# A change to a kernel

A Trainium2 kernel in raw Bass. Each change is traced through the code before it is run; then its result is given, and at the end why.

## The inputs

From the reference program:

~~~python
D_MODEL = 1024
BATCH = 1
SEQ = 256
DEPTH = 1
SSM_D_INNER = D_MODEL
SSM_HEAD_DIM = 64
SSM_HEADS = SSM_D_INNER // SSM_HEAD_DIM
SSM_GROUPS = 4
SSM_D_STATE = 128
SSM_CONV = 4
SSM_CHUNK = 128
SSM_CONV_DIM = SSM_D_INNER + 2 * SSM_GROUPS * SSM_D_STATE
SB_HEAD_DIM = 128
SB_HEADS = 4
SB_QBLK = 128
NSA_HEAD_DIM = 64
NSA_Q_HEADS = 8
NSA_KV_HEADS = 2
CMP_STRIDE = 16
CMP_LEN = 2 * CMP_STRIDE
SEL_BLOCK = 64
N_SEL = 8
WINDOW = 512
NSA_QBLK = 32
D_FF = 11 * D_MODEL // 4
FFN_CONV = 3
NORM_EPS = 1e-6
NEG = -1e30
BIG = 1e30
IN_SPLIT_SIZES = (SSM_D_INNER, SSM_CONV_DIM, SSM_HEADS, 3 * SB_HEADS * SB_HEAD_DIM,
                  NSA_Q_HEADS * NSA_HEAD_DIM, 6 * NSA_KV_HEADS * NSA_HEAD_DIM, 3 * NSA_Q_HEADS, 3 * D_MODEL)
D_IN = sum(IN_SPLIT_SIZES)
DIFF_HEADS = 4
DIFF_HEAD_DIM = 64
DIFF_WIDTH = DIFF_HEADS * 2 * DIFF_HEAD_DIM
FOX_HEADS = 8
FOX_HEAD_DIM = 64
FOX_WIDTH = FOX_HEADS * FOX_HEAD_DIM
MIX_WIDTH = DIFF_WIDTH + FOX_WIDTH
D_FF_2 = 4 * D_MODEL
def setup_inputs(seed=0):
    out = dict(first_inputs(seed))
    for name, value in second_inputs(seed + 1).items():
        if name != "x":
            out[name + "_2"] = value
    return out
def setup_inputs(seed=0):
    import zlib
    import numpy as np
    out = dict(_drawn_inputs(seed))
    spreads = {}
    factors = {'ssm_conv_b': 4.544,
     'ssm_norm': 3.914,
     'cmp_pos_k': 64.0,
     'cmp_pos_v': 30.805,
     'post_mix_norm': 2.853,
     'pre_ffn_norm': 3.006,
     'ffn_conv_b': 13.972,
     'post_ffn_norm': 13.892,
     'b_f_2': 44.312,
     'lam_q1_2': 200.0,
     'lam_k1_2': 3.288,
     'lam_q2_2': 22.4,
     'cmp_w1_k': 3.688,
     'cmp_w2_k': 3.757,
     'ln_attn_pre_2': 3.599,
     'lam_k2_2': 8.0,
     'subln_g_2': 23.929,
     'ln_attn_post_2': 15.787,
     'ln_mlp_pre_2': 5.159,
     'ln_mlp_post_2': 18.785}
    for name, (base, spread) in spreads.items():
        noise = np.random.default_rng([zlib.crc32(name.encode()), seed]).standard_normal(out[name].shape)
        drawn = base * np.exp(spread * noise) if base else spread * noise
        out[name] = __import__('jax').numpy.asarray(drawn.astype(out[name].dtype))
    for name, factor in factors.items():
        out[name] = (out[name] * factor).astype(out[name].dtype)
    return out
~~~

## The kernel

This version passes the check below. Parts that the changes do not touch are left out, as marked.

~~~python
import math
from contextlib import ExitStack
import numpy as np
import concourse.bass as bass
from concourse import mybir
F32 = mybir.dt.float32
F32R = mybir.dt.float32r
ALU = mybir.AluOpType
ACT = mybir.ActivationFunctionType
AX = mybir.AxisListType
T, D, P = 256, 1024, 128
KC = D // P
# ... lines 13 to 15 left out
SSM_H, SB_H, NSA_H, CMP_N = 16, 4, 8, 15
# ... lines 17 to 21 left out
SLOPES = [2.0 ** (-8.0 * (h + 1) / NSA_H) for h in range(NSA_H)]
UNITS = ([("sbq", i) for i in range(2)] + [("sbk", i) for i in range(2)] + [("sbv", i) for i in range(2)]
# ... lines 24 to 26 left out
U_FFN1 = len(UNITS)
U_FFN1_END = U_FFN1 + UP1 + DOWN1
UNITS2 = ([(n, i) for i in range(2) for n in ("dq", "dk", "dv")]
          + [(n, i) for i in range(2) for n in ("fq", "fk", "fv")] + [("wo2", i) for i in range(4)])
U_FFN2 = U_FFN1_END + len(UNITS2)
# ... lines 32 to 34 left out
BANK, _uses = {}, [0, 0, 0]
for _n, _name in enumerate(UNITS):
    BANK[_name] = (_n % 3, _uses[_n % 3])
    _uses[_n % 3] += 1
FFN1_BANK0 = list(_uses)
# ... lines 40 to 42 left out
    BANK[_name] = (_n % 3, _uses[_n % 3])
    _uses[_n % 3] += 1
FFN2_BANK0 = list(_uses)
# ... lines 46 to 76 left out
    for tb in range(2):
# ... lines 78 to 99 left out
def program(nc, stream, params, consts, cmpw, x_in, out):
    ctx = ExitStack()
    with ctx:
        sems = {}
        def S(name):
            if name not in sems:
                sems[name] = ctx.enter_context(nc.semaphore(name))
            return sems[name]
# ... lines 108 to 119 left out
        area = sb("area", [P, 58 * 256])
# ... lines 121 to 124 left out
        scratch = nc.dram_tensor("t5_rows", (4, P, 384), F32, kind="Internal").ap()
# ... lines 126 to 128 left out
        po = pb("po", [P, 512])
        def V(kib, *dims):
            n = int(np.prod(dims))
            o = int(kib * 256)
            ap = area[:, o:o + n]
            if len(dims) == 1:
                return ap
            names = "abcd"[:len(dims)]
            return ap.rearrange(f"p ({' '.join(names)}) -> p {' '.join(names)}",
                                **dict(zip(names[1:], dims[1:])))
# ... lines 139 to 148 left out
        def prm_(name):
            o, w = PCOLS[name]
            return prm[:, o:o + w]
# ... lines 152 to 154 left out
        ident, ones, gt, le = cst_("ident"), cst_("ones"), cst_("gt"), cst_("le")
# ... lines 156 to 158 left out
        x_tok, sq = V(0, 2, D), V(8, KC, T)
# ... lines 160 to 164 left out
        xbc = V(36, 16, T)
        xc = [V(52, 2, T), V(54, 2, T)]
        xs_tok, xdt = V(0, 2, D), V(8, 2, D)
# ... lines 168 to 170 left out
        kk, cm, vv = V(52, 2, T), V(54, 2, T), V(56, 2, T)
# ... lines 172 to 180 left out
        yT, sqy = V(20, KC, T), V(28, KC, T)
        sq_ffn = V(36, KC, T)
        fx, facc, fg, fu = V(0, 2, T), V(4, 2, T), V(8, T), V(10, 2, T)
        upd = [V(16, T), V(17, T)]
        dq, dk, dv = V(0, 4, T), V(4, 4, T), V(8, 2, 512)
        fq, fk, fv = V(12, 4, T), V(16, 4, T), V(20, 2, 512)
        t5 = V(44, 4, 384)
        sm2 = [V(30, 2, 384), V(33, 2, 384)]
        pr2 = [V(36, 2, 384), V(39, 2, 384)]
# ... lines 190 to 197 stand in the diff
        small40 = small(2, 40)
        dtx, dt_, dta = small(2, 16), small(2, 16), small(2, 16)
# ... lines 200 to 215 left out
        class Order:
            def __init__(self, eng, name):
                self.eng, self.sem, self.n = eng, S(name), 0
            def did(self, ins):
                ins.then_inc(self.sem, 1)
                self.n = self.n + 1
            def sync(self):
                self.eng.wait_ge(self.sem, self.n)
# ... lines 224 to 233 left out
        def claim(pe, region, name):
            k = USE[region].index(name)
            if k:
                pe.wait_ge(S(f"{region}_read"), k)
        def written(ins, region):
            ins.then_inc(S(f"{region}_written"), 1)
        def await_psum(eng, region, name):
            eng.wait_ge(S(f"{region}_written"), USE[region].index(name) + 1)
        def read(ins, region):
            ins.then_inc(S(f"{region}_read"), 1)
# ... lines 244 to 250 left out
        def _(sp):
# ... lines 252 to 275 left out
            out_rows = out.rearrange("b (tb p) d -> (b p) tb d", p=P)
# ... lines 277 to 279 left out
                sp.dma_start(out_rows[:, :, cols], x_tok[:, :, cols]).then_inc(S("out_stored"), 16)
# ... lines 281 to 286 stand in the diff
                    gp.wait_ge(S("acc_copied"), 4 if n == 3 else 8)
                else:
                    for i in range(4):
# ... lines 290 to 296 stand in the diff
                if i:
                    gp.wait_ge(S("conv_odd"), i)
                blk = 2 * i + 1
                for s_ in (1, 2, 3):
# ... lines 301 to 307 stand in the diff
                                           ALU.mult))
# ... lines 309 to 324 stand in the diff
                else:
                    gp.wait_ge(S("T_written"), USE["T"].index(f"seg{g - 1}") + 1)
# ... lines 327 to 332 stand in the diff
                await_value(gp, ("br", n))
                G.did(gp.tensor_tensor(m_[:, 0, :], m_[:, 0, :], m_[:, 1, :], ALU.add))
# ... lines 335 to 341 stand in the diff
                    gp.wait_ge(S("tap_product"), c * 2 + s_)
                    if s_ == 2:
                        gp.wait_ge(S("value_tap1"), c + 1)
                    gp.tensor_tensor(facc[:, 1, s_:T], facc[:, 1, s_:T], tap[:, s_ - 1, 0:T - s_], ALU.add)\
                        .then_inc(S("value_tap1" if s_ == 1 else "value_taps"), 1)
            value_taps(0)
            await_read(gp, "O", "t5")
# ... lines 349 to 361 stand in the diff
                elif j >= 2:
                    gp.wait_ge(S("S_written"), USE["S"].index(f"f{j - 2}") + 1)
# ... lines 364 to 370 stand in the diff
            def unit_ready(u):
# ... lines 372 to 402 left out
            def run_unit(name, gate=None):
                u = UIDX[name]
                b, n = BANK[name]
                unit_ready(u)
                bank_free(b, n)
                if name[0] in ("sbv", "vv", "z", "dv", "fv"):
                    unit_a(u % SLOTS, b)
                else:
# ... lines 411 to 426 stand in the diff
                written(pe.matmul(po[:, 256:512], ones, dgr[:, :, :], start=True, stop=True), "O")
            def operand_gate(n):
                def gate(k):
# ... lines 430 to 436 stand in the diff
                    bank_free(b[j][0], b[j][1])
                for k in range(KC):
                    gate(k)
                    for j in range(2):
                        slot = (u + j) % SLOTS
                        for nb in range(2):
                            mm = three_acc(pj[b[j][0]][:, nb * T:(nb + 1) * T], slot, k * 256 + nb * P, k,
# ... lines 444 to 457 stand in the diff
                return pe.matmul(o_, w_lo[:, slot, c:c + P], a_hi[:, k, :], start=False, stop=last,
                                 skip_group_check=True)
            pe.wait_ge(S("base_loaded"), 16)
            claim(pe, "S", "x")
            for tb in range(2):
                pe.wait_ge(S(f"x_loaded{tb}"), 16)
# ... lines 464 to 484 left out
            def narrow_turn(use, n):
                claim(pe, "O", use)
                await_read(pe, "O", "dt" if n == 40 else "flog")
                for tb in range(2):
                    mm = transpose(po[:, tb * 64:tb * 64 + n], narrow[0:n, tb * P:(tb + 1) * P])
                written(mm, "O")
# ... lines 491 to 497 left out
            def sb_later(p):
                claim(pe, "T", f"sb{p}")
                pe.wait_ge(S("sb_lk_ready"), p + 1)
                for hh in range(2):
                    pe.matmul(pt[:, hh, 0:256], gt, sb_lk[p][:, hh, 0:256], start=True, stop=True)
                    pe.matmul(pt[:, hh, 128:256], ones, sb_lk[p][:, hh, 256:384], start=False, stop=True,
                              skip_group_check=True)
                    mm = pe.matmul(pt[:, hh, 256:384], gt, sb_lk[p][:, hh, 256:384], start=True, stop=True)
                written(mm, "T")
            def sb_apply(p):
                claim(pe, "O", f"sb{p}")
                pe.wait_ge(S("sb_w_ready"), p + 1)
                for hh in range(2):
                    h = 2 * p + hh
# ... lines 512 to 518 stand in the diff
                run_unit(n)
            for n in (("sbq", 0), ("sbq", 1), ("sbk", 0), ("sbk", 1)):
                await_value(pe, n)
            sb_scores(0)
            run_unit(("xbc", 1))
# ... lines 524 to 530 left out
            run_unit(("xbc", 3))
            sb_apply(1)
            for i in range(4, 8):
                run_unit(("xbc", i))
# ... lines 535 to 543 stand in the diff
                for m in range(4):
                    blk = (q % 2) * 4 + m
                    mm = transpose((ps, pt)[q // 2][:, q % 2, m * P:(m + 1) * P],
                                   xbc[:, blk, (q // 2) * P:(q // 2 + 1) * P])
# ... lines 548 to 556 stand in the diff
            written(mm, "T")
            for g in range(4):
                mm = pe.matmul(ps[:, 0, g * P:(g + 1) * P], xbc[:, 8 + g, P:T], xbc[:, 12 + g, P:T],
                               start=True, stop=True)
            written(mm, "S")
# ... lines 562 to 639 left out
            def nsa_scores(r):
                j, b = r // 2, r % 2
                claim(pe, "S", f"n{r}")
                if r == 0:
                    await_value(pe, ("kk", 0))
# ... lines 645 to 701 left out
                pe.wait_ge(S("mix_hi"), k + 1)
                pe.wait_ge(S("mix_lo"), k + 1)
# ... lines 704 to 712 stand in the diff
            def block_out(nb):
                return acc[nb // 2][:, (nb % 2) * T:(nb % 2 + 1) * T]
            def down(slot, chunk, first=False):
                for kc in range(2):
                    for nb in range(8):
                        mm = three_acc(block_out(nb), slot, kc * D + nb * P, chunk + kc,
                                       first and kc == 0 and nb % 2 == 0, False)
                mm.then_inc(S("unit_done"), 1)
            def last_down(slot, chunk, n):
                for nb in range(8):
                    for kc in range(2):
# ... lines 724 to 739 stand in the diff
            def hidden_ready(n):
                pe.wait_ge(S("u_hi"), n)
                pe.wait_ge(S("u_lo"), n)
            def ffn1_step(i, odd, first=False):
                u = i * 3 + (u0 - 1)
# ... lines 745 to 755 left out
                ffn1_step(j * 2 + 2, False)
# ... lines 757 to 763 stand in the diff
            run_unit(("dv", 0))
            narrow_turn("flog_tok", 8)
            def d_scores(h):
                claim(pe, "S", f"d{h}")
                if h == 0:
                    pe.wait_ge(S("acc_copied"), 4)
                if h % 2 == 0:
                    await_value(pe, ("dq", h // 2))
                    await_value(pe, ("dk", h // 2))
# ... lines 773 to 869 left out
            def up2(u, slot, b, n, gate=None):
                unit_ready(u)
# ... lines 872 to 878 stand in the diff
                unit_ready(u)
                hidden_ready(i + (UP1 + 1))
                down(slot, chunk, first)
            def ffn2_step(i, m, q, first=False):
                up2(i * 2 + (v0 - 2), (v0 - 2 + 2 * q) % 3, q, m + FFN2_BANK0[q])
# ... lines 884 to 901 left out
        def _(act):
            A = Order(act, "act_order")
            def split(base, m=0):
# ... lines 905 to 908 left out
                act.activation(w_hi[:, slot, :], w_raw[:, slot, :], ACT.Copy).then_inc(S("w_hi_done"), 1)
            ahead_of = [0]
            def ahead(name_or_u):
                u = UIDX[name_or_u] if isinstance(name_or_u, tuple) else name_or_u
                while ahead_of[0] <= min(u + 2, N_UNITS - 1):
                    split(ahead_of[0])
                    ahead_of[0] += 1
                return u
            def token_major(name, dst):
# ... lines 918 to 920 left out
                for tb in range(2):
                    ins = act.activation(dst[:, tb, :], pj[b][:, tb * 256:(tb + 1) * 256], ACT.Copy,
                                         scale=rcol[:, tb:tb + 1])
                ins.then_inc(S(f"pj_read{b}"), 1)
            def operand(n, gname, sq_t):
                g = prm_(gname)
                for k in range(KC):
                    act.wait_ge(S("x_ready"), KC * n + k + 1)
                    act.activation(a_hi[:, k, :], xT[:, k, :], ACT.Copy, scale=g[:, k:k + 1]).then_inc(S("opnd_hi"), 1)
                    act.activation(sq_t[:, k, :], xT[:, k, :], ACT.Square).then_inc(S("sq_ready"), 1)
            def root(n):
                await_psum(act, "O", f"norm{n}")
# ... lines 933 to 945 left out
            def conv_first(i):
                ahead(("xbc", i))
                await_value(act, ("xbc", i))
                for m in range(2):
                    blk = 2 * i + m
                    act.activation(xbc[:, blk, :], xc[i % 2][:, m, :], ACT.Identity,
                                   bias=prm_("cb")[:, blk:blk + 1], scale=prm_("cw")[:, 48 + blk:49 + blk])\
# ... lines 953 to 959 stand in the diff
                A.did(act.activation(sb_l[p], ps[:, :, 0:384], ACT.Abs))
                A.sync()
                A.did(act.activation(sb_ls[p], sb_l[p], ACT.Exp, scale=-1.0))
# ... lines 963 to 978 left out
            conv_first(2)
            sb_hi(0)
            sb_exp(1)
            conv_first(3)
# ... lines 983 to 996 stand in the diff
            act.wait_ge(S("dtx_ready"), 1)
            A.did(act.activation(dt_e, dtx, ACT.Abs))
            A.sync()
            A.did(act.activation(dt_e, dt_e, ACT.Exp, scale=-1.0))
            A.sync()
            act.activation(dt_e, dt_e, ACT.Ln, bias=1.0).then_inc(S("dte_ready"), 1)
            act.activation(gate, small40[:, :, 16:40], ACT.Tanh, scale=0.5).then_inc(S("gate_tanh"), 1)
            for q in range(4):
                if q % 2 == 0:
                    await_psum(act, "ST"[q // 2], "xs")
                act.activation(xs_tok[:, q // 2, (q % 2) * 512:(q % 2 + 1) * 512], (ps, pt)[q // 2][:, q % 2, :],
                               ACT.Copy).then_inc(S("xs_tok_ready"), 1)
# ... lines 1009 to 1011 left out
            for g in range(2):
                for half in range(2):
                    act.activation(ck[half * 64:half * 64 + 64, :, g, :], cm[g * 64:g * 64 + 64, :, half:T:2],
                                   ACT.Copy).then_inc(S("ck_ready"), 1)
# ... lines 1016 to 1031 left out
            act.activation(hid_t[0:64, :, 0:30], po[0:64, 0:128].rearrange("p (v x) -> p v x", v=2)[:, :, 0:30],
                           ACT.Tanh, scale=0.5).then_inc(S("hid_tanh"), 1)
# ... lines 1034 to 1039 left out
            for b in set(BANK[("z", i)][0] for i in range(4)):
                act.wait_ge(S(f"pj_read{b}"), max(BANK[("z", i)][1] for i in range(4) if BANK[("z", i)][0] == b) + 1)
# ... lines 1042 to 1053 left out
            act.activation(ry, ssy, ACT.Sqrt, bias=eps_t, scale=1.0 / 256).then_inc(S("y_root"), 1)
            def gm_tanh(i):
# ... lines 1056 to 1058 left out
                act.activation(pair, pair, ACT.Tanh, scale=0.5).then_inc(S("gm_tanh"), 1)
# ... lines 1060 to 1062 left out
            for k in range(KC):
                if k % 4 == 0:
                    await_psum(act, "ST"[k // 4], "yt")
                act.activation(a_hi[:, 8 + k, :], (ps, pt)[k // 4][:, (k // 2) % 2, (k % 2) * T:(k % 2 + 1) * T],
                               ACT.Copy, scale=nw[:, k:k + 1]).then_inc(S("y_hi"), 1)
# ... lines 1068 to 1077 left out
            def nsa_out_hi(j):
                await_psum(act, "O", f"n{j}")
                act.activation(a_hi[:, 20 + j, :], po[:, (j % 2) * T:(j % 2 + 1) * T], ACT.Copy).then_inc(S("y_hi"), 1)
# ... lines 1081 to 1089 left out
            for n in range(8):
                ahead(("br", n))
                act.wait_ge(S("mixed_ready"), n + 1)
                act.activation(a_hi[:, n, :], mixt[n % 2][:, 0, :], ACT.Copy, scale=0.5).then_inc(S("mix_hi"), 1)
            def out_units(tag, n):
                warm_root()
                for i in range(4):
# ... lines 1097 to 1099 left out
                    for m in range(2):
                        act.activation(sqy[:, 2 * i + m, :], pj[b][:, m * T:(m + 1) * T], ACT.Square)\
                           .then_inc(S("sq_ready"), 1)
# ... lines 1103 to 1119 left out
            def up1_taps(c, b, n, first=False):
                act.wait_ge(S(f"pj_read{b}"), n + 1)
                for m in range(2):
                    act.activation(facc[:, m, :], fx[:, m, :], ACT.Identity,
                                   bias=prm[:, bass.ds(c + (fb + m * UP1), 1)],
                                   scale=prm[:, bass.ds(c + (fw + 4 * UP1 + m * UP1), 1)])\
# ... lines 1126 to 1128 left out
                for s_ in (1, 2):
                    act.activation(tap[:, s_ - 1, :], fx[:, 1, :], ACT.Copy,
                                   scale=prm[:, bass.ds(c + (fw + (2 - s_) * 2 * UP1 + UP1), 1)])\
# ... lines 1132 to 1138 left out
            u0 = U_FFN1
# ... lines 1140 to 1193 left out
            def f_out_hi(j):
                await_psum(act, "O", f"f{j}")
                act.activation(a_hi[:, 12 + j, :], po[:, 0:T], ACT.Copy).then_inc(S("mix2_hi"), 1)
# ... lines 1197 to 1233 left out
            act.activation(a_hi[:, 8:12, :], odn, ACT.Copy, scale=1.0 - LAMBDA_INIT).then_inc(S("odn_hi"), 1)
# ... lines 1235 to 1239 left out
            def up2_hi(i, chunk):
                act.wait_ge(S("fu_ready"), i + (UP1 + 1))
                act.activation(a_hi[:, chunk:chunk + 2, :], fu, ACT.Copy).then_inc(S("u_hi"), 1)
            v0 = U_FFN2
# ... lines 1244 to 1258 left out
            for tb in range(2):
                act.activation(x_tok[:, tb, 0:512], (ps, pt)[tb][:, 0, :], ACT.Copy).then_inc(S("out_ready0"), 1)
            act.wait_ge(S("out_turned"), 2)
            act.activation(x_tok[:, 0, 512:1024], ps[:, 1, :], ACT.Copy).then_inc(S("out_ready1"), 1)
        @block.vector
        def _(dve):
# ... lines 1265 to 1271 left out
            def ahead(name_or_u):
                u = UIDX[name_or_u] if isinstance(name_or_u, tuple) else name_or_u
                while ahead_of[0] <= min(u + 2, N_UNITS - 1):
                    split(ahead_of[0])
                    ahead_of[0] += 1
                return u
            def tt(o_, a, b, op):
                return dve.tensor_tensor(o_, a, b, op)
# ... lines 1280 to 1284 left out
            def channel_major(name, dst, scale=None):
# ... lines 1286 to 1288 left out
                ins = tt(dst, two(pj[b]), rbc2, ALU.mult) if scale is None \
                    else stt(dst, two(pj[b]), scale, rbc2, ALU.mult, ALU.mult)
                ins.then_inc(S(f"pj_read{b}"), 1)
            def operand_lo(n, gname, k):
                g = prm_(gname)
# ... lines 1294 to 1300 stand in the diff
                dve.tensor_scalar(dgr[:, 0, :], ident, rcol[:, 0:1], None, ALU.mult)
                dve.tensor_scalar(dgr[:, 1, :], ident, rcol[:, 1:2], None, ALU.mult).then_inc(S("diag_ready"), 1)
                await_psum(dve, "O", f"rbc{n}")
                read(dve.tensor_copy(rbc[:, :], po[:, 256:512]), "O")
                await_read(dve, "O", f"rbc{n}")
# ... lines 1306 to 1312 left out
            read(dve.memset(hid, 0.0), "S")
# ... lines 1314 to 1320 stand in the diff
                channel_major(("sbk", i), sbk[:, 2 * i:2 * i + 2, :])
# ... lines 1322 to 1328 stand in the diff
                    dve.wait_ge(S("conv_tap3"), 2 * (i - 1))
                    dve.wait_ge(S("conv_odd"), i - 1)
                channel_major(("xbc", i), xc[i % 2])
                await_value(dve, ("xbc", i))
# ... lines 1333 to 1335 left out
                for s_ in (1, 2, 3):
                    blk = 2 * i
                    c = (3 - s_) * 16 + blk
                    ins = stt(xbc[:, blk, s_:T], xc[i % 2][:, 0, 0:T - s_], prm_("cw")[:, c:c + 1], xbc[:, blk, s_:T],
                              ALU.mult, ALU.add)
                    if s_ == 3:
                        ins.then_inc(S("conv_even"), 1)
# ... lines 1343 to 1383 left out
            await_read(dve, "O", "dt_tok")
# ... lines 1385 to 1395 left out
            for q in range(4):
                dve.wait_ge(S("xs_tok_ready"), q + 1)
                ins = tt(xdt[:, q // 2, (q % 2) * 512:(q % 2 + 1) * 512].rearrange("p (h c) -> p h c", h=8),
# ... lines 1399 to 1416 left out
            def ssm_out(g):
                await_psum(dve, "O", f"y{g}")
                dve.wait_ge(S("xd_ready"), 1)
# ... lines 1420 to 1442 left out
            for v in range(2):
                ins = stt(hid[0:64, v, :].rearrange("p (g n) -> p g n", g=2)[:, :, 0:15],
# ... lines 1445 to 1458 left out
            for hb in range(2):
                ins = tt(cmp_e[:, :, hb * 64:(hb + 1) * 64], ps[:, hb, 0:128].rearrange("p (t x) -> p t x", t=2),
# ... lines 1461 to 1477 left out
            tt(ce, ce, crc.unsqueeze(2).to_broadcast([P, 16, 16]), ALU.mult).then_inc(S("cmp_p_ready"), 1)
# ... lines 1479 to 1496 left out
            for k in range(KC):
                dve.wait_ge(S("y_hi"), 4 + (k | 1) + 1)
                ins = stt(a_lo[:, 8 + k, :], (ps, pt)[k // 4][:, (k // 2) % 2, (k % 2) * T:(k % 2 + 1) * T],
# ... lines 1500 to 1512 left out
            def scale_probs(idx, p_):
                for t in range(2):
                    cols = slice(0, 128) if t == 0 else slice(128, 384)
                    for hb in range(2):
                        c = t * 2 + hb
                        ins = dve.tensor_scalar(p_[idx % 2][:, hb, cols], p_[idx % 2][:, hb, cols],
                                                rcp[idx % 2][:, c:c + 1], None, ALU.mult)
                ins.then_inc(S("probs_ready"), 1)
            def nsa_soft(r):
                j = r // 2
                await_psum(dve, "S", f"n{r}")
                for hb in range(2):
                    ins = stt(sm[r % 2][:, hb, :], cst_("alibi"), SLOPES[hb * 4 + j], ps[:, hb, 0:384], ALU.mult, ALU.add)
# ... lines 1526 to 1555 left out
            for n in range(8):
# ... lines 1557 to 1561 left out
                stt(m_[:, 0, :], gm[n], 1.0, pj[b][:, 0:T], ALU.add, ALU.mult).then_inc(S("br_ssm_read"), 1)
                stt(m_[:, 1, :], gm[8 + n], 1.0, pj[b][:, T:2 * T], ALU.add, ALU.mult).then_inc(S(f"pj_read{b}"), 1)
                stt(m_[:, 2, :], gm[16 + n], 1.0, ps[:, n % 2, 0:T], ALU.add, ALU.mult).then_inc(S("br_nsa_read"), 1)
# ... lines 1565 to 1568 left out
            def post(n, gname, ready, nxt=None):
# ... lines 1570 to 1573 left out
                for k in range(KC):
                    if k >= 2:
                        dve.wait_ge(S("y_scaled"), 6 * (n // 2) + k - 1)
                    stt(xT[:, k, :], upd[k] if k < 2 else yT[:, k, :], g[:, k:k + 1], xT[:, k, :], ALU.mult, ALU.add)\
                        .then_inc(S(ready), 1)
                    if nxt and k:
                        operand_lo(nxt[0], nxt[1], k - 1)
                if nxt:
# ... lines 1582 to 1593 stand in the diff
                tt(fx, two(pj[b]), rbc2, ALU.mult).then_inc(S(f"pj_read{b}"), 1)
            def up1_taps(c):
                dve.wait_ge(S("gate_tap2"), c + 1)
                for s_ in (1, 2):
# ... lines 1598 to 1610 left out
            u0 = U_FFN1
# ... lines 1612 to 1631 left out
            ffn1_step(2, False)
            with dve.Fori(1, DOWN1 // 2) as j:
# ... lines 1634 to 1647 stand in the diff
            o2 = PCOLS["ws2"][0]
            tt(ws_lo[:, 0:64], prm[:, o2:o2 + 64], ws_hi[:, 0:64].bitcast(F32), ALU.subtract)\
                .then_inc(S("ws_ready"), 1)
            lv = prm_("lam").rearrange("p (a b d) -> p a b d", a=2, b=2)
            lt_ = lamt.rearrange("p (a d) -> p a d", a=2)
# ... lines 1653 to 1662 stand in the diff
            V_.sync()
            V_.did(dve.tensor_scalar(lamv[:, 5:6], lamv[:, 4:5], -1.0, None, ALU.mult))
            V_.sync()
            V_.did(stt(lamv[:, 6:7], lamv[:, 4:5], 1.0, lamv[:, 5:6], ALU.max, ALU.max))
# ... lines 1667 to 1671 left out
            ahead(("dv", 0))
            await_read(dve, "O", "flog_tok")
# ... lines 1674 to 1680 stand in the diff
            def d_probs(h):
                idx = 8 + h
# ... lines 1683 to 1693 left out
                for t, cols in enumerate(halves):
                    ins = stt(p_[:, 0, cols], p_[:, 1, cols], r_[:, 2 * t + 1:2 * t + 2], p_[:, 0, cols],
                              ALU.mult, ALU.add)
                ins.then_inc(S("probs_ready"), 1)
# ... lines 1698 to 1751 left out
            for q in range(2):
                ins = stt(odn[:, 2 * q:2 * q + 2, :], od[:, 2 * q:2 * q + 2, :], prm_("subln"),
                          ps[:, q, :].rearrange("p (a t) -> p a t", a=2), ALU.mult, ALU.mult)
                if q == 0:
                    ins.then_inc(S("odn_ready"), 1)
# ... lines 1757 to 1759 left out
            stt(a_lo[:, 8:12, :], odn, 1.0 - LAMBDA_INIT, a_hi[:, 8:12, :].bitcast(F32), ALU.mult, ALU.subtract)\
                .then_inc(S("odn_lo"), 1)
# ... lines 1762 to 1773 stand in the diff
                dve.wait_ge(S(f"pj_read{b}"), n + 1)
# ... lines 1775 to 1779 left out
            v0 = U_FFN2
# ... lines 1781 to 1784 left out
            def ffn2_step(i, m, q, first=False):
# ... lines 1786 to 1789 left out
                split(v0 + 1 + 2 * q, m * 2)
            ffn2_step(2, 0, 2, first=True)
            with dve.Fori(1, UP2 // 3) as m:
# ... lines 1793 to 1800 stand in the diff
            dve.tensor_copy(x_tok[:, 1, 512:1024], pt[:, 1, :]).then_inc(S("out_ready1"), 1)
def pack(v):
    def cols(w, c, n=256):
        return w[:, c:c + n].reshape(KC, P, n).transpose(1, 0, 2).reshape(P, KC * n)
# ... lines 1805 to 1848 left out
    def spread(a):
        return a.reshape(-1, P).T
# ... lines 1851 to 1879 left out
~~~

## The check

Each version is built for the chip and then run in the instruction-level simulator with its race detector on. The run must end, and the outputs must be finite and agree with the reference within bounds. A version can fail by a data race, a semaphore race, a deadlock, NaN or inf, wrong values, a read of memory that it has not written, or a refusal by the build. The simulator fills memory that was never written with NaN and refuses most reads of bytes that still belong to an earlier tile. The race detector takes semaphore waits and drains, with what follows from them, as order. Queue order serves between TensorE's matmuls and transposes, except in the row-tile case below; on another engine it does not order a compute instruction's write after an earlier compute instruction's read, whatever the distance. It also counts as data races, when nothing orders them, two engines on one PSUM bank and 32-partition quadrant, reads included; two matmuls from different row tiles of one tiling mode into one bank and quadrant; and two Pool instructions in which different Q7 cores both read or both write the same 16 partitions, the cores being counted from each operand's start partition. A wait on an engine's compute instruction covers its earlier compute instructions. Most reads of SBUF or PSUM bytes last written under another tensor's name are refused, padding included.

## Change 1, to the kernel above

~~~diff
--- before.py
+++ after.py
@@ -190,8 +190,9 @@
         ptr2 = [V(24, 2, 384), V(27, 2, 384)]
         od, odsq, dg8, odn = V(50, 4, T), V(0, 4, T), V(4, 8, P), V(0, 4, T)
         lfle = [V(54, 2, 2, P), V(56, 2, 2, P)]
-        t5_sb, narrow = V(12, 384), V(56, T)
-        tap, conv_tap = V(14, 2, T), V(57, T)
+        t5_sb, narrow = V(12, 384), V(12, T)
+        tap, conv_tap, conv_tap0 = V(14, 2, T), V(57, T), V(56, T)
+        ssq, ssq_last = V(18, T), V(19, T)
         y_tok = x_tok
         rt, rcol, eps_t, warm = small(2), small(2), small(1), small(1)
         dgr = sb("dgr", [P, 2, P])
@@ -281,6 +282,15 @@
             sp.wait_ge(S("out_stored"), 32)
         @block.gpsimd
         def _(gp):
+            G = Order(gp, "pool_order")
+            def sum_squares(n, sq_t):
+                for k in range(1, 6):
+                    gp.wait_ge(S("sq_ready"), KC * n + k + 1)
+                    ins = gp.tensor_tensor(ssq, sq_t[:, 0, :] if k == 1 else ssq, sq_t[:, k, :], ALU.add)
+                    if k < 5:
+                        G.did(ins)
+                        G.sync()
+                ins.then_inc(S("ssq_ready"), 1)
             def scale_y(n):
                 await_read(gp, "O", f"rbc{n}")
                 if n in (3, 7):
@@ -290,7 +300,6 @@
                         await_value(gp, ("wo" if n == 1 else "wo2", i))
                 for k in range(2, KC):
                     gp.tensor_tensor(yT[:, k, :], yT[:, k, :], rbc[:, :], ALU.mult).then_inc(S("y_scaled"), 1)
-            G = Order(gp, "pool_order")
             def conv_odd(i):
                 await_value(gp, ("xbc", i))
                 gp.wait_ge(S("conv_tap3"), 2 * i + 2)
@@ -301,7 +310,7 @@
                     c = (3 - s_) * 16 + blk
                     if s_ == 3:
                         gp.wait_ge(S("tap3_product"), i + 1)
-                        gp.tensor_tensor(xbc[:, blk, s_:T], xbc[:, blk, s_:T], narrow[:, 0:T - s_], ALU.add)\
+                        gp.tensor_tensor(xbc[:, blk, s_:T], xbc[:, blk, s_:T], conv_tap0[:, 0:T - s_], ALU.add)\
                             .then_inc(S("conv_odd"), 1)
                         continue
                     G.did(gp.tensor_scalar(conv_tap, xc[i % 2][:, 1, :], prm_("cw")[:, c:c + 1], None,
@@ -309,16 +318,12 @@
                     G.sync()
                     G.did(gp.tensor_tensor(xbc[:, blk, s_:T], xbc[:, blk, s_:T], conv_tap[:, 0:T - s_], ALU.add))
                     G.sync()
+            sum_squares(0, sq)
             gp.wait_ge(S("prm_loaded"), 16)
             for i in range(8):
                 conv_odd(i)
             await_psum(gp, "O", "sb1")
             gp.dma_start(cmp_w1, cmpw.rearrange("v p c e -> p v c e")).then_inc(S("cmpw_loaded"), 16)
-            gp.wait_ge(S("xs_tok_ready"), 4)
-            gp.tensor_tensor(xs_tok.rearrange("p t (h c) -> p t h c", h=SSM_H),
-                             xs_tok.rearrange("p t (h c) -> p t h c", h=SSM_H),
-                             prm_("ssm_d").unsqueeze(1).unsqueeze(3).to_broadcast([P, 2, SSM_H, 64]),
-                             ALU.mult).then_inc(S("xd_ready"), 1)
             for g in range(4):
                 if g == 0:
                     gp.wait_ge(S("dta_ready"), 1)
@@ -327,6 +332,12 @@
                 gp.tensor_tensor(gdt, gt.unsqueeze(1).unsqueeze(1).to_broadcast([P, 2, 4, P]),
                                  dta[:, :, 4 * g:4 * g + 4].unsqueeze(3).to_broadcast([P, 2, 4, P]),
                                  ALU.mult).then_inc(S("gdt_ready"), 1)
+                if g == 0:
+                    gp.wait_ge(S("xs_tok_ready"), 4)
+                    gp.tensor_tensor(xs_tok.rearrange("p t (h c) -> p t h c", h=SSM_H),
+                                 xs_tok.rearrange("p t (h c) -> p t h c", h=SSM_H),
+                                 prm_("ssm_d").unsqueeze(1).unsqueeze(3).to_broadcast([P, 2, SSM_H, 64]),
+                                 ALU.mult).then_inc(S("xd_ready"), 1)
             for n in range(8):
                 m_ = mixt[n % 2]
                 gp.wait_ge(S("br_ssm_read"), n + 1)
@@ -335,7 +346,9 @@
                 G.sync()
                 gp.wait_ge(S("br_nsa_read"), n + 1)
                 gp.tensor_tensor(m_[:, 0, :], m_[:, 0, :], m_[:, 2, :], ALU.add).then_inc(S("mixed_ready"), 1)
+            sum_squares(1, sqy)
             scale_y(1)
+            sum_squares(2, sq_ffn)
             def value_taps(c):
                 gp.wait_ge(S("value_tap2"), c + 1)
                 for s_ in (1, 2):
@@ -349,13 +362,14 @@
             gp.dma_start(scratch, t5_sb[0:4, :].unsqueeze(1).to_broadcast([4, P, 384])).then_inc(S("t5_scratch"), 16)
             with gp.Fori(1, UP1) as c:
                 value_taps(c)
+            sum_squares(3, sqy)
+            scale_y(3)
+            sum_squares(4, sq_ffn)
             gp.wait_ge(S("t5_scratch"), 16)
-            for h in range(4):
-                gp.dma_start(t5[:, h, 128:384], bass.AP(scratch.tensor, h * P * 384 + 127, [[383, P], [1, 256]]))\
-                  .then_inc(S("t5_ready"), 16)
-                gp.dma_start(t5[:, h, 0:128], bass.AP(scratch.tensor, h * P * 384 + 255, [[383, P], [1, 128]]))\
-                  .then_inc(S("t5_ready"), 16)
-            scale_y(3)
+            gp.dma_start(t5[:, :, 128:384], bass.AP(scratch.tensor, 127, [[383, P], [P * 384, 4], [1, 256]]))\
+              .then_inc(S("t5_ready"), 16)
+            gp.dma_start(t5[:, :, 0:128], bass.AP(scratch.tensor, 255, [[383, P], [P * 384, 4], [1, 128]]))\
+              .then_inc(S("t5_ready"), 16)
             for j in range(4):
                 if j == 0:
                     gp.wait_ge(S("lf_ready"), 1)
@@ -364,7 +378,10 @@
                 gp.tensor_tensor(lfle[j % 2], le.unsqueeze(1).unsqueeze(1).to_broadcast([P, 2, 2, P]),
                                  lf[:, :, 2 * j:2 * j + 2].unsqueeze(3).to_broadcast([P, 2, 2, P]),
                                  ALU.mult).then_inc(S("lfle_ready"), 1)
+            sum_squares(5, sqy)
             scale_y(5)
+            sum_squares(6, sq_ffn)
+            sum_squares(7, sqy)
             scale_y(7)
         @block.tensor
         def _(pe):
@@ -411,16 +428,14 @@
                     unit_b(u % SLOTS, b, 8 if name[0] == "wo2" else 0, gate)
             def transpose(out_, in_):
                 return pe.transpose(out_, in_, ident[0:in_.shape[0], 0:in_.shape[0]])
-            def stat(n, sq_t, *chunks):
-                for k in chunks:
-                    if k == 0:
-                        claim(pe, "O", f"norm{n}")
-                    pe.wait_ge(S("sq_ready"), KC * n + k + 1)
+            def stat(n):
+                claim(pe, "O", f"norm{n}")
+                for part, (tile, ready) in enumerate(((ssq, "ssq_ready"), (ssq_last, "ssq_last_ready"))):
+                    pe.wait_ge(S(ready), n + 1)
                     for tb in range(2):
-                        mm = pe.matmul(po[:, tb:tb + 1], sq_t[:, k, tb * P:(tb + 1) * P], ones[:, 0:1],
-                                       start=(k == 0 and tb == 0), stop=(k == KC - 1), skip_group_check=True)
-                    if k == KC - 1:
-                        written(mm, "O")
+                        mm = pe.matmul(po[:, tb:tb + 1], tile[:, tb * P:(tb + 1) * P], ones[:, 0:1],
+                                       start=(part == 0 and tb == 0), stop=(part == 1), skip_group_check=True)
+                written(mm, "O")
             def spread(n):
                 claim(pe, "O", f"rbc{n}")
                 pe.wait_ge(S("diag_ready"), n + 1)
@@ -430,7 +445,7 @@
                     pe.wait_ge(S("opnd_hi"), KC * n + k + 1)
                     pe.wait_ge(S("opnd_lo"), KC * n + k + 1)
                 return gate
-            def first_pair(n, sq_t, u, b):
+            def first_pair(n, u, b):
                 gate = operand_gate(n // 2)
                 for j in range(2):
                     unit_ready(u + j)
@@ -444,14 +459,9 @@
                                            k == 0 and nb == 0, k == KC - 1)
                         if k == KC - 1:
                             mm.then_inc(S("unit_done"), 1)
-                        if k == KC - 1 and j == 0:
-                            spread(n)
-                    if k == 3:
-                        stat(n, sq_t, 0, 1, 2, 3)
-                    elif k == 4:
-                        stat(n, sq_t, 4, 5)
-                    elif k == 5:
-                        stat(n, sq_t, 6, 7)
+                    if k == 6:
+                        stat(n)
+                spread(n)
             def three_acc(o_, slot, c, k, first, last):
                 pe.matmul(o_, w_hi[:, slot, c:c + P], a_hi[:, k, :], start=first, stop=False, skip_group_check=True)
                 pe.matmul(o_, w_hi[:, slot, c:c + P], a_lo[:, k, :], start=False, stop=False, skip_group_check=True)
@@ -512,7 +522,7 @@
                     mm = weigh(po[:, hh * T:(hh + 1) * T], sbv[:, 0, h * P:(h + 1) * P],
                                sbv[:, 1, h * P:(h + 1) * P], sb_w[p][:, hh, :])
                 written(mm, "O")
-            stat(0, sq, *range(KC))
+            stat(0)
             spread(0)
             run_unit(("sbq", 0), operand_gate(0))
             for n in (("sbq", 1), ("sbk", 0), ("sbk", 1), ("sbv", 0), ("sbv", 1), ("xbc", 0)):
@@ -535,9 +545,7 @@
             claim(pe, "O", "dt")
             pe.wait_ge(S("ws_ready"), 1)
             narrow_products(40)
-            run_unit(("kk", 0))
-            narrow_turn("dt_tok", 40)
-            pe.wait_ge(S("xbc_silu"), 4)
+            pe.wait_ge(S("xbc_silu"), 2)
             claim(pe, "S", "xs")
             claim(pe, "T", "xs")
             for q in range(4):
@@ -548,9 +556,12 @@
                 if q == 1:
                     written(mm, "S")
             written(mm, "T")
+            run_unit(("kk", 0))
+            narrow_turn("dt_tok", 40)
             run_unit(("kv", 0))
             claim(pe, "T", "cb")
             claim(pe, "S", "cb")
+            pe.wait_ge(S("xbc_silu"), 4)
             for g in range(4):
                 mm = pe.matmul(pt[:, g // 2, (g % 2) * T:(g % 2 + 1) * T], xbc[:, 8 + g, 0:P], xbc[:, 12 + g, :],
                                start=True, stop=True)
@@ -704,9 +715,7 @@
             def out_products(tag, n, gate=None):
                 for i in range(4):
                     run_unit((tag, i), gate if i == 0 else None)
-                    if i:
-                        stat(n, sqy, 2 * i - 2, 2 * i - 1)
-                stat(n, sqy, 6, 7)
+                stat(n)
                 spread(n)
             out_products("wo", 1, mixed_gate)
             acc = [ps[:, 0, :], ps[:, 1, :], pt[:, 0, :], pt[:, 1, :]]
@@ -724,16 +733,14 @@
                         mm = three_acc(block_out(nb), slot, kc * D + nb * P, chunk + kc, False, kc == 1)
                     if nb % 2:
                         mm.then_inc(S("unit_done" if nb == 7 else "acc_bank_done"), 1)
-                    if nb in (5, 7):
-                        stat(n, sqy, nb - 5, nb - 4)
-                stat(n, sqy, 4, 5, 6, 7)
+                stat(n)
                 spread(n)
             def up1(u, slot, parity, n, gate=None):
                 unit_ready(u)
                 bank_free(parity, n)
                 unit_b(slot, parity, 0, gate)
             u0 = U_FFN1
-            first_pair(2, sq_ffn, u0, ((0, FFN1_BANK0[0]), (1, FFN1_BANK0[1])))
+            first_pair(2, u0, ((0, FFN1_BANK0[0]), (1, FFN1_BANK0[1])))
             claim(pe, "O", "t5")
             o = PCOLS["rel"][0]
             written(pe.matmul(po[0:4, 0:384], prm[0:33, o:o + 4], cst_("onehot")[0:33, :], start=True, stop=True), "O")
@@ -757,7 +764,7 @@
             unit_ready(U_FFN1_END - 1)
             hidden_ready(UP1)
             last_down((U_FFN1_END - 1) % 3, 8, 3)
-            first_pair(4, sq_ffn, U_FFN1_END, (BANK[("dq", 0)], BANK[("dk", 0)]))
+            first_pair(4, U_FFN1_END, (BANK[("dq", 0)], BANK[("dk", 0)]))
             claim(pe, "O", "flog")
             pe.wait_ge(S("ws_ready"), 2)
             narrow_products(8)
@@ -872,7 +879,7 @@
                 bank_free(b, n)
                 unit_b(slot, b, 0, gate)
             v0 = U_FFN2
-            first_pair(6, sq_ffn, v0, ((0, FFN2_BANK0[0]), (1, FFN2_BANK0[1])))
+            first_pair(6, v0, ((0, FFN2_BANK0[0]), (1, FFN2_BANK0[1])))
             await_read(pe, "S", "odn")
             await_read(pe, "T", "f3")
             def down2(u, slot, i, chunk, first=False):
@@ -953,7 +960,7 @@
                        .then_inc(S("conv_tap3"), 1)
                 if i:
                     act.wait_ge(S("conv_odd"), i)
-                act.activation(narrow, xc[i % 2][:, 1, :], ACT.Copy, scale=prm_("cw")[:, blk:blk + 1])\
+                act.activation(conv_tap0, xc[i % 2][:, 1, :], ACT.Copy, scale=prm_("cw")[:, blk:blk + 1])\
                    .then_inc(S("tap3_product"), 1)
             def sb_logs(p):
                 await_psum(act, "S", f"sb{p}")
@@ -983,14 +990,20 @@
             sb_hi(1)
             o = PCOLS["ws1"][0]
             act.activation(ws_hi, prm[:, o:o + 320], ACT.Copy).then_inc(S("ws_hi"), 1)
-            for i in range(4, 8):
-                conv_first(i)
-            ahead(("kk", 0))
-            for q in range(4):
+            def silu(q):
                 act.wait_ge(S("conv_even"), 2 * (q + 1))
                 act.wait_ge(S("conv_odd"), 2 * (q + 1))
                 act.activation(xbc[:, 4 * q:4 * q + 4, :], xbc[:, 4 * q:4 * q + 4, :], ACT.Silu)\
                    .then_inc(S("xbc_silu"), 1)
+            conv_first(4)
+            conv_first(5)
+            silu(0)
+            silu(1)
+            conv_first(6)
+            conv_first(7)
+            silu(2)
+            ahead(("kk", 0))
+            silu(3)
             await_psum(act, "O", "dt_tok")
             read(act.activation(small40, po[:, 0:128].rearrange("p (b x) -> p b x", b=2)[:, :, 0:40], ACT.Copy), "O")
             act.activation(ea, prm_("a_log"), ACT.Exp).then_inc(S("ea_ready"), 1)
@@ -1294,7 +1307,11 @@
                 dve.wait_ge(S("opnd_hi"), KC * n + k + 1)
                 stt(a_lo[:, k, :], xT[:, k, :], g[:, k:k + 1], a_hi[:, k, :].bitcast(F32), ALU.mult,
                     ALU.subtract).then_inc(S("opnd_lo"), 1)
-            def norm_tail(n):
+            def norm_tail(n, sq_t, before_root=None):
+                dve.wait_ge(S("sq_ready"), KC * (n + 1))
+                tt(ssq_last, sq_t[:, 6, :], sq_t[:, 7, :], ALU.add).then_inc(S("ssq_last_ready"), 1)
+                if before_root:
+                    before_root()
                 await_read(dve, "O", f"norm{n}")
                 V_.did(dve.reciprocal(rcol, rt))
                 V_.sync()
@@ -1314,7 +1331,7 @@
             read(dve.memset(hid_t, 0.0), "T")
             for k in range(KC):
                 operand_lo(0, "g_mix1", k)
-            norm_tail(0)
+            norm_tail(0, sq)
             for i in range(2):
                 channel_major(("sbq", i), sbq[:, 2 * i:2 * i + 2, :], 128.0 ** -0.5)
             for i in range(2):
@@ -1322,7 +1339,6 @@
             ahead(("sbv", 1))
             def narrow_out(use, n):
                 await_psum(dve, "O", use)
-                dve.wait_ge(S("conv_odd"), 8)
                 read(tt(narrow[0:n, :], po[0:n, 0:T], rbc[0:n, :], ALU.mult), "O")
             def conv(i):
                 if i >= 2:
@@ -1582,12 +1598,11 @@
                     operand_lo(nxt[0], nxt[1], KC - 1)
             for i in range(4):
                 ahead(("wo", i))
-            norm_tail(1)
+            norm_tail(1, sqy)
             for i in range(4):
                 await_value(dve, ("wo", i))
             post(1, "g_postmix1", "x_ready", (1, "g_ffn1"))
-            ahead(U_FFN1)
-            norm_tail(2)
+            norm_tail(2, sq_ffn, lambda: ahead(U_FFN1))
             fw = PCOLS["fw"][0]
             def up1_out(b, u_done):
                 dve.wait_ge(S("unit_done"), u_done)
@@ -1634,14 +1649,14 @@
                 ffn1_step(j * 2 + 1, True)
                 ffn1_step(j * 2 + 2, False)
             ahead_of[0] = U_FFN1_END + 1
-            def acc_copy(n):
-                for q in range(4):
+            def acc_copy(n, *banks):
+                for q in banks:
                     dve.wait_ge(S("sq_ready"), KC * n + 2 * q + 2)
                     dve.tensor_copy(yT[:, 2 * q:2 * q + 2, :], (ps, pt)[q // 2][:, q % 2, :]
                                     .rearrange("p (a t) -> p a t", a=2)).then_inc(S("acc_copied"), 1)
             ahead(U_FFN1_END - 1)
-            acc_copy(3)
-            norm_tail(3)
+            acc_copy(3, 0, 1, 2)
+            norm_tail(3, sqy, lambda: acc_copy(3, 3))
             dve.wait_ge(S("acc_copied"), 4)
             post(3, "g_postffn1", "x_ready", (2, "g_mix2"))
             dve.wait_ge(S("ws_hi"), 2)
@@ -1653,10 +1668,10 @@
             V_.did(tt(lt_, lv[:, :, 0, :], lv[:, :, 1, :], ALU.mult))
             V_.sync()
             dve.tensor_reduce(lamv[:, 0:2], lt_, AX.X, ALU.add).then_inc(S("lam_sums"), 1)
-            ahead(("dq", 0))
-            norm_tail(4)
+            norm_tail(4, sq_ffn, lambda: ahead(("dq", 0)))
             channel_major(("dq", 0), dq[:, 0:2, :], 64.0 ** -0.5)
             channel_major(("dk", 0), dk[:, 0:2, :])
+            dve.wait_ge(S("t5_scratch"), 16)
             narrow_out("flog", 8)
             dve.wait_ge(S("lam_exp"), 1)
             V_.did(stt(lamv[:, 4:5], lamv[:, 2:3], LAMBDA_INIT, lamv[:, 3:4], ALU.add, ALU.subtract))
@@ -1674,7 +1689,7 @@
             tt(fl, fl, prm_("b_f").unsqueeze(1).to_broadcast([P, 2, 8]), ALU.add).then_inc(S("flx_ready"), 1)
             def d_soft(h):
                 await_psum(dve, "S", f"d{h}")
-                dve.wait_ge(S("t5_ready"), 8 * 16)
+                dve.wait_ge(S("t5_ready"), 2 * 16)
                 read(tt(sm2[h % 2], ps[:, :, 0:384], t5[:, h, :].unsqueeze(1).to_broadcast([P, 2, 384]), ALU.add), "S")
                 await_read(dve, "S", f"d{h}")
                 maxima(8 + h, sm2)
@@ -1762,12 +1777,11 @@
             f_out_lo(3)
             for i in range(4):
                 ahead(("wo2", i))
-            norm_tail(5)
+            norm_tail(5, sqy)
             for i in range(4):
                 await_value(dve, ("wo2", i))
             post(5, "g_postmix2", "x_ready", (3, "g_ffn2"))
-            ahead(U_FFN2)
-            norm_tail(6)
+            norm_tail(6, sq_ffn, lambda: ahead(U_FFN2))
             def up2_out(n, b, u_done):
                 dve.wait_ge(S("unit_done"), u_done)
                 tt(fx, two(pj[b]), rbc2, ALU.mult).then_inc(S(f"pj_read{b}"), 1)
@@ -1793,8 +1807,8 @@
                 for q in range(3):
                     ffn2_step(m * 3 + q, m, q)
             ffn2_step(UP2 - 1, UP2 // 3, 0)
-            acc_copy(7)
-            norm_tail(7)
+            acc_copy(7, 0, 1, 2)
+            norm_tail(7, sqy, lambda: acc_copy(7, 3))
             dve.wait_ge(S("acc_copied"), 8)
             post(7, "g_postffn2", "x_final")
             dve.wait_ge(S("out_turned"), 2)
~~~

### Trace

1. Hunks in order.
- Names: `narrow` moves V(56) to V(12,T). `conv_tap0` takes V(56). `ssq` and `ssq_last` are V(18) and V(19).
- Pool: `sum_squares(n)` for n=0..7, `conv_tap0` read, xd product after gdt 0, t5 DMAs merged from eight to two and moved.
- PE: `stat(n)` has four matmuls from two tiles, spread comes after the pair loop, and xs transposes precede kk with `xbc_silu` at 2, then 4 before cb.
- ACT: `conv_tap0`, silus interleaved.
- DVE: `norm_tail` adds chunks 6 and 7, `narrow_out` loses `conv_odd`≥8, flog gains a `t5_scratch` wait, bank 3 of `acc_copy` moves, and the t5 wait becomes 32.

2. Arithmetic of the sum. k=1 writes sq[0]+sq[1]; k=2..5 add chunks 2..5; DVE adds 6+7. All eight are covered once. For n=0 the waits are `sq_ready` 2,3,4,5,6; for n=7 they are 58..62, and DVE waits 64. Each Pool add with k<5 does G.did and G.sync, so its in-place successor is ordered; k=5 increments `ssq_ready` to n+1, which PE awaits. The operands are SBUF only, so Pool may take them.

3. PSUM flags in `stat`. Only part 0, tb 0 has start=True: it clears the bits of the po bank. tb 1 finds column 1 clear and overwrites, and part 1 adds on both columns. Per the Trainium skill's PSUM page this is the sound idiom. `spread` starts a new group at 256:512 after the norm read by ACT, since diag depends on rcol.

4. Is `ssq` reused while PE still reads it? sum_squares(1) follows wo squares, which follow rbc 0. sum_squares(2) follows scale_y(1), which awaits rbc1. n=3 follows the FFN, whose outputs use rbc2; n=4 follows scale_y(3), and n=5..7 repeat the pattern. DVE reaches the next `ssq_last` only past its own rbc read. The chain through PE's stat closes it.

5. Bytes 18..20 KiB. upd is 16 and 17, yT starts at 20, and fk is 16..20. fk's values arrive after norm 4, and sum_squares(5) waits for squares of wo2, past all f score products. Nothing printed overlaps while live; the early SSM and NSA names at lines 160-180 are partly unseen.

6. `narrow` at 12 for dt. sq is 8..16, so chunk 4 lies there; Pool read it before ssq_ready, PE, root and rbc. xdt is 8..16 as well, but its write needs dt, hence the dt_tok read after PE's transposes. The cmp_w1 address is not printed.

7. `narrow` at 12 for flog. t5_sb spans 12..13.5, read by the scratch DMA. `dve.wait_ge(S("t5_scratch"), 16)` takes the full count of a single DMA. fq covers 12..16; the printed PE order puts the flog turn soon after dv 0, and DVE awaits the flog_tok read. dv ends at 12.

8. What did the removed `conv_odd`≥8 also order? xc[0] is V(52) and xc[1] V(54), which kk and cm reuse. conv(7) waits only for `conv_odd`≥6, so Pool's reads in conv_odd(6) of xc[0] are not covered by that. PE's kk unit does not wait for silu 3: xs before it waits for 2, and silu(1) waits for conv_odd 4. ACT's `ahead` in conv_first(6) may split kk before its conv_odd wait. Thus a kk write by DVE ahead of the dt_tok await could race with Pool.

9. Testing step 8 further. `await_read(dve, "O", "dt_tok")` is a strong line: ACT reads dt_tok only after silu(3), which waits for conv_odd 8. A kk write after that line is ordered; one before it needs its own wait. The DVE lines 1343-1383 and 1385-1395, where this would be decided, are left out. It remains an open risk.

10. Silu moves. silu(0) and silu(1) need conv_even and conv_odd 2 and 4, both from convs whose conv_first ran already. silu(2) needs 6, with conv_first(4), (5) done. DVE conv(6) needs conv_tap3≥10 and conv_odd≥5, available without silu. No cycle shows. xs reads blocks 0..7, silus 0 and 1 exactly; cb reads 8..15 after 4.

11. ACT writes `conv_tap0` for i after conv_odd≥i, and Pool reads after tap3_product≥i+1. The tile shares 56..57 with vv, whose reuse is later; a token-major ACT write would lie past silu(3).

12. The xd product. Pool waits for xs_tok_ready 4 after gdt 0. dta depends on the dt chain, and ACT's xs_tok copies do not wait for gdt. ssm_out awaits xd_ready. seg 0 needs only gdt 0, so no cycle. The in-place write could already follow xs_tok_ready 4 immediately in the earlier order; now it is later, so no read is newly exposed.

13. t5 DMAs. Source maximum for one head is 127*383+127+255=49023, below 49152; for the second form it is 48641+255+127=49023. The destination has partitions in dim 0, with rows of 256 and 128 inside 384. Total increments are 2*16, and DVE waits 32, the full count of both. Issue after `t5_scratch` 16 is kept. t5 at 44..50 misses sq_ffn at 36..44 and od at 50.

14. `norm_tail` callbacks. For n=2 PE's units u and u+1 were split by the wo ahead calls, up to u+1, so moving ahead(U_FFN1) cannot starve the pair before stat. For n=4, ahead(U_FFN1_END-1) split up to U_FFN1_END+1. For n=6, ahead(wo2,3) gives U_FFN2+1. For n=3, bank 3 is copied after sq_ready 32, so ACT's read of the bank is over; acc_copied still reaches 4, then 8. Pool waits for it, not the reverse.

15. Weighing. Counts, flags, bytes and waits close in the printed code. The riskiest new access is `narrow` at V(12) for flog, closed by the added `t5_scratch` wait. The one real doubt is xc reuse by kk once `conv_odd`≥8 is gone, which would be a data race; its deciding lines are unseen. The forecast is a pass, with a data race as the alternative.

Verdict before the run: it passes the check (chance of passing: 64 in 100).

### Result

The version passed the check.

## Why change 1 passed

A near version failed with a data race:

~~~text
RaceCondition: Single-core race (core 0)
WRITE(area) without proper synchronization with prior op READ(area) that updates t5_scratch to 16, but this WRITE only waited on t5_scratch >= 0. The prior op is SDMA packets on SWDGE queue 0 (qPoolDynamic) engines 0,1,2,3 (#1 on engine 0).
Prior Instruction I-336 :  PL DMACopy wait:S[O_read]>=21 out=[dt.float32@t5_rows_set:[[384, 512], [1, 1], [1, 384]]] in=[dt.float32@area_set+3072:[[14848, 4], [0, 128], [1, 384]]] queue=qPoolDynamic mode=Copy oob_is_err=True cce_op=AluOpType.bypass single_packet=False ant_dge_precooked=False  update:S[t5_scratch]+=16
[cut]
~~~

From that version to this one:

~~~diff
--- before.py
+++ after.py
@@ -1672,4 +1672,5 @@
             channel_major(("dq", 0), dq[:, 0:2, :], 64.0 ** -0.5)
             channel_major(("dk", 0), dk[:, 0:2, :])
+            dve.wait_ge(S("t5_scratch"), 16)
             narrow_out("flog", 8)
             dve.wait_ge(S("lam_exp"), 1)
~~~

The easiest place to break is `narrow`, now `V(12, T)`, the start of `t5_sb` at `V(12, 384)`. Pool's scratch DMA reads `t5_sb[0:4, :]`, elements 3072 to 3455 of four partitions. `narrow_out("flog", 8)` writes `narrow[0:8, :]`, elements 3072 to 3327. In the kernel before the change `narrow` was `V(56, T)`, away from that source.

The line that orders the pair is `dve.wait_ge(S("t5_scratch"), 16)`, one DMA's full increment. Without it, the near version's message names I-336, reading `area_set+3072` (12 * 256) over four partitions, and a write to `area` that "only waited on t5_scratch >= 0". The write itself is not named; that it is the flog write is very likely, since this wait is the only difference.

No other chain covers it. Pool issues the DMA before its `Fori`, and its own `gp.wait_ge(S("t5_scratch"), 16)` follows `sum_squares(4, sq_ffn)`. So the `ssq_ready` that leads to DVE's rbc says nothing of the DMA's end. The rule comes from the Trainium skill's DMA page, and the message fits it: of the counts on its semaphore only the full one shows that a DMA is done; here Pool's later compute increments do not. A corrupted bias table on a chip is not run.

The trace in hindsight. Step 7 decided it: it set `narrow` against `t5_sb` and closed the overlap with the `t5_scratch` wait, which the near version shows to be necessary. It did not show why Pool's later wait gives no cover. Steps 8 and 9 left open whether kk may overwrite `xc[0]` while `conv_odd(6)` reads it, once the `conv_odd` wait for 8 is gone; the pass settles that for the simulator's detector only, as the deciding DVE lines are left out. Steps 5, 6, 11 and 12 also leaned on unprinted addresses or lines, among them the `cmp_w1` address and the place of vv's write.

To carry over. When a buffer is moved onto bytes that a DMA reads as its source, check that the first new writer waits for that DMA's full completion count, directly or through an engine that waited for it before signalling.
